# A change to a kernel

A Trainium2 kernel in raw Bass. Each change is traced through the code before it is run; then its result is given, and at the end why.

## The inputs

From the reference program:

~~~python
D_MODEL = 1024
BATCH = 1
SEQ = 128
DEPTH = 2
DEC_BATCH = 1
DEC_SEQ = 512
PAST_LEN = 128
GRID_W = 64
A_HEAD = 64
A_WIDTH = D_MODEL
A_HEADS = A_WIDTH // A_HEAD
A_DECAY_RANK = 64
A_ICLR_RANK = 64
A_GATE_RANK = 128
A_COLS = 3 * A_WIDTH + 2 * A_DECAY_RANK + 2 * A_ICLR_RANK + A_GATE_RANK
POOL_WINDOWS = (2, 4, 8, 16)
B_GROUPS = len(POOL_WINDOWS)
B_WIDTH = D_MODEL // 2
B_GROUP = B_WIDTH // B_GROUPS
C_WIDTH = D_MODEL // 2
C_CONV = 31
IN_COLS = A_COLS + B_WIDTH + 2 * C_WIDTH + 3 * D_MODEL
P_HEADS = 8
P_KEYS = 128
P_EXPERTS = P_KEYS * P_KEYS
P_QDIM = 256
P_HALF = P_QDIM // 2
P_TOPK = 16
P_CHUNK = 128
EPS = 1e-6
GN_EPS = 64e-5
LN_EPS = 1e-5
kernel_name = 'hybrid_rwkv7_pool_conformer_peer_dit'
~~~

The reference program's inputs, by name, type and shape:

~~~text
x_prompt: float32 [1, 128, 1024]
x_sample: float32 [1, 512, 1024]
state_rwkv: float32 [1, 2, 2, 16, 64, 64]
c: float32 [1, 1024]
c_ctx: float32 [1024]
ada_w: float32 [2, 1024, 6144]
ada_b: float32 [2, 6144]
norm1_g: float32 [2, 1024]
norm2_g: float32 [2, 1024]
w_in: float32 [2, 1024, 8064]
shift_mu: float32 [2, 3456]
decay_w0: float32 [2, 2, 1024]
decay_w2: float32 [2, 2, 64, 1024]
iclr_a0: float32 [2, 2, 1024]
iclr_a2: float32 [2, 2, 64, 1024]
gate_g2: float32 [2, 128, 1024]
k_k: float32 [2, 1024]
k_a: float32 [2, 1024]
r_k: float32 [2, 16, 64]
gn_g: float32 [2, 1024]
gn_b: float32 [2, 1024]
w_a_out: float32 [2, 1024, 1024]
pool_w: float32 [2, 4, 128, 128]
pool_b: float32 [2, 4, 128]
pool_scale: float32 [2, 512]
w_b_out: float32 [2, 512, 1024]
conv_w: float32 [2, 31, 512]
conv_b: float32 [2, 512]
cln_g: float32 [2, 512]
cln_b: float32 [2, 512]
w_c_out: float32 [2, 512, 1024]
w_out: float32 [2, 1024, 1024]
peer_wq: float32 [2, 1024, 2048]
peer_keys: float32 [2, 8, 2, 128, 128]
peer_u: float32 [2, 16384, 1024]
peer_v: float32 [2, 16384, 1024]
final_g: float32 [1024]
~~~

## The kernel

This version passes the check below. Parts that the changes do not touch are left out, as marked.

~~~python
from contextlib import ExitStack
import concourse.bass as bass
from concourse import mybir
F32 = mybir.dt.float32
U32 = mybir.dt.uint32
ALU = mybir.AluOpType
ACT = mybir.ActivationFunctionType
AX = mybir.AxisListType
P = 128
D = 1024
KB = D // P
LAT, CTX = 512, 128
T = LAT + CTX
TILES = T // P
LAYERS = 2
HD = 64
CH = 64
NCH, NLAT, NCTX = T // CH, LAT // CH, CTX // CH
GRID_W = 64
ROWS = LAT // GRID_W
TAPS = 31
HEADS_Q, KEYS, TOPK, EXPERTS = 8, 128, 16, 16384
SLOTS = HEADS_Q * TOPK
EPS, GN_EPS, LN_EPS = 1e-6, 64e-5, 1e-5
DECAY = 0.6065306597126334
B_R, B_K, B_V, B_LO, B_POOL, B_CONV, B_GATE = 0, 8, 16, 24, 27, 31, 39
R_ADA, R_MU, R_W0, R_A0, R_KK, R_KA = 0, 48, 75, 91, 107, 115
R_N1, R_N2, R_RK, R_GNG, R_GNB, R_PB, R_PS, R_CB, R_LG, R_LB, R_C, R_CC, R_FG = 0, 8, 16, 24, 32, 40, 44, 48, 52, 56, 60, 68, 76
SH1, SC1, GT1, SH2, SC2, GT2 = range(6)
SEGMENTS = ((0, LAT), (LAT, CTX))
# ... lines 31 to 36 stand in the diff
    def __call__(self, ins):
        self.n += 1
        ins.then_inc(self.sem, 1)
        self.eng.wait_ge(self.sem, self.n)
class Stage:
    def __init__(self, nc, name):
        self.nc, self.name, self.ctx, self.nums = nc, name, ExitStack(), []
    def sem(self, name):
        s = self.ctx.enter_context(self.nc.semaphore(f"{self.name}_{name}"))
        self.nums.append(s.num)
        return s
    def close(self):
        self.nc.all_engine_barrier()
        nums = sorted(self.nums)
        runs = [n for n in nums if n - 1 not in nums]
        for n in runs:
            end = n
            while end in nums:
                end += 1
            self.nc.gpsimd.sem_clear(range(n, end))
        self.nc.all_engine_barrier()
        self.ctx.close()
class Model:
    def __init__(self, nc, ctx, dram):
        self.nc, self.dram = nc, dram
        def sb(name, shape, dt=F32):
            return ctx.enter_context(nc.sbuf_tensor(name, shape, dt))
        self.x = sb("x", [P, KB, T])
        self.h = sb("h", [P, KB, T])
        self.ya = sb("ya", [P, KB, T])
        self.lo = sb("lo", [P, 3, T])
        self.w = sb("w", [P, WRING, KB, P])
        self.par = sb("par", [P, 3, P])
        self.mod = sb("mod", [P, 6, KB, 2])
        self.scale = sb("scale", [P, 2, KB, 2])
        self.silu_c = sb("silu_c", [P, KB, 2])
        self.ident = sb("ident", [P, P])
# ... lines 74 to 76 left out
        self.tri = sb("tri", [P, 2, P])
        self.tri1 = sb("tri1", [P, 2, P])
        self.trid = sb("trid", [P, 2, CH])
        self.reset = sb("reset", [P, NCH, CH])
# ... lines 81 to 83 left out
        self.arena = sb("arena", [P, 27008])
# ... lines 85 to 87 left out
        self.ps = [ctx.enter_context(nc.psum_tensor(f"ps{i}", [P, 1024], F32)) for i in range(4)]
        self.w_in = dram["w_in"].rearrange("l (k p) (b c) -> l b p k c", p=P, c=P)
    def bank(self, n):
        return self.ps[n // 2][:, 512 * (n % 2):512 * (n % 2) + 512]
    def take(self, *shape):
        n = 1
        for s in shape:
            n *= s
        a = self.arena[:, self.used:self.used + n]
        self.used += n
        assert self.used <= self.arena.shape[1], self.used
        if len(shape) == 2:
            a = a.rearrange("p (a b) -> p a b", b=shape[1])
        if len(shape) == 3:
            a = a.rearrange("p (a b c) -> p a b c", b=shape[1], c=shape[2])
        return a
def stage_constants(m):
# ... lines 105 to 107 left out
    with nc.Block() as block:
        @block.gpsimd
        def _(eng):
# ... lines 111 to 120 left out
            ch(eng.tensor_copy(m.ident[:, :], m.block[:, 0, :]))
            for i in range(2):
                ch(eng.tensor_copy(m.tri[:, i, :], m.block[:, 6, :]))
            ch(eng.affine_select(out=m.tri[:, 0, :], in_=m.tri[:, 0, :], compare_op=ALU.is_ge, fill=0.0,
                                 base=-1, pattern=[[1, P]], channel_multiplier=-1))
            ch(eng.affine_select(out=m.tri[:, 1, :], in_=m.tri[:, 1, :], compare_op=ALU.is_ge, fill=0.0,
# ... lines 127 to 129 left out
            for i, e in enumerate((EPS, GN_EPS, LN_EPS)):
# ... lines 131 to 134 left out
        def _(eng):
# ... lines 136 to 139 left out
            for i in range(2):
                ch(eng.tensor_tensor(m.tri1[:, i, :], m.tri[:, 1 - i, :], m.level[:, 0, :], ALU.mult))
                ch(eng.tensor_tensor(m.trid[:, i, :], m.tri[:, i, 0:CH], m.tri[:, i, CH:P], ALU.add))
                ch(eng.tensor_tensor(m.trid[:, i, :], m.trid[:, i, :], m.ident[:, 0:CH], ALU.add))
                ch(eng.tensor_tensor(m.trid[:, i, :], m.trid[:, i, :], m.ident[:, CH:P], ALU.add))
    st.close()
def stage_load_x(m):
# ... lines 147 to 151 left out
    with nc.Block() as block:
# ... lines 153 to 157 left out
        def _(eng):
            eng.wait_ge(landed, 32)
            for n in range(TILES * KB // 4):
# ... lines 161 to 163 left out
                for j in range(4):
                    mm = eng.transpose(m.bank(n % 8)[:, P * j:P * j + P], xt[:, t, P * (k0 + j):P * (k0 + j) + P],
                                       m.ident[:, :])
                mm.then_inc(turned, 1)
        @block.vector
        def _(eng):
            for n in range(TILES * KB // 4):
                t, k0 = n // 2, 4 * (n % 2)
                eng.wait_ge(turned, n + 1)
                eng.tensor_copy(m.x[:, k0:k0 + 4, P * t:P * t + P],
                                m.bank(n % 8).rearrange("p (a b) -> p a b", b=P)).then_inc(copied, 1)
    st.close()
def stage_params(m, l):
# ... lines 177 to 199 left out
    with nc.Block() as block:
        @block.sync
        def _(eng):
            for tile, r, src in loads:
                eng.dma_start(rows[r:r + src.shape[0], tile, :], src).then_inc(landed, 16)
        @block.tensor
        def _(eng):
            eng.wait_ge(landed, 16 * len(loads))
            for i, n in enumerate(sizes):
                mm = eng.transpose(m.bank(0)[:, P * i:P * i + n], rows[0:n, i, :], m.ident[0:n, 0:n])
            mm.then_inc(turned, 1)
        @block.scalar
        def _(eng):
            eng.wait_ge(copied, 1)
            for i, r in enumerate((R_C, R_CC)):
                eng.activation(t1[:, :, i], m.par[:, 1, r:r + KB], ACT.Sigmoid).then_inc(sig, 1)
        @block.vector
        def _(eng):
            ch = Chain(eng, dve)
            eng.wait_ge(turned, 1)
            for i, n in enumerate(sizes):
                ch(eng.tensor_copy(m.par[:, i, 0:n], m.bank(0)[:, P * i:P * i + n]))
            eng.sem_inc(copied, 1)
            eng.wait_ge(sig, 2)
            for i, r in enumerate((R_C, R_CC)):
                ch(eng.tensor_tensor(m.silu_c[:, :, i], t1[:, :, i], m.par[:, 1, r:r + KB], ALU.mult))
    st.close()
def stage_modulation(m, l):
# ... lines 228 to 235 left out
    with nc.Block() as block:
# ... lines 237 to 245 left out
        def _(eng):
# ... lines 247 to 257 left out
            for n in range(6 * KB):
                mm = eng.transpose(m.bank(4)[:, 2 * n:2 * n + 2], rows[0:2, n // KB, P * (n % KB):P * (n % KB) + P],
                                   m.ident[0:2, 0:2])
            mm.then_inc(turned, 1)
        @block.vector
        def _(eng):
# ... lines 264 to 271 left out
            turned_rows = m.bank(4)[:, 0:12 * KB].rearrange("p (b c) -> p b c", c=2)
            ch(eng.tensor_tensor(mod, turned_rows, m.par[:, 0, R_ADA:R_ADA + 6 * KB].unsqueeze(2).to_broadcast([P, 6 * KB, 2]), ALU.add))
            for i, (sec, r) in enumerate(((SC1, R_N1), (SC2, R_N2))):
# ... lines 275 to 281 left out
def stage_norm(m, which):
# ... lines 283 to 288 left out
    with nc.Block() as block:
        @block.scalar
        def _(eng):
# ... lines 292 to 296 left out
            for k in range(KB):
                eng.wait_ge(scaled, k + 1)
                if which == 2:
                    eng.activation(m.h[:, k, :], sq[:, k, :], ACT.Copy, scale=m.par[:, 1, R_FG + k:R_FG + k + 1])
                    continue
                for i, (c0, n) in enumerate(SEGMENTS):
# ... lines 303 to 321 left out
def shift_mix(m, ch, pad, tmp, mu, dst):
    eng = ch.eng
    n = T + 2
    ch(eng.tensor_tensor(tmp, pad[:, 0:n], pad[:, 2:n + 2], ALU.add))
    ch(eng.scalar_tensor_tensor(out=tmp, in0=tmp, scalar=0.5, in1=pad[:, 1:n + 1],
                                op0=ALU.mult, op1=ALU.subtract))
    for c0, w, off in ((0, LAT, 0), (LAT, CTX, 2)):
        ch(eng.scalar_tensor_tensor(out=dst[:, c0:c0 + w], in0=tmp[:, c0 + off:c0 + off + w], scalar=mu,
# ... lines 330 to 333 left out
def project(eng, m, psum, slot, src, blocks=range(KB)):
    for k in blocks:
        for c0, n in SEGMENTS:
            mm = eng.matmul(psum[:, c0:c0 + n], m.w[:, slot, k, :], src[:, k, c0:c0 + n],
                            start=(k == 0), stop=(k == KB - 1))
    return mm
def stage_lowrank(m, l):
# ... lines 341 to 346 left out
    with nc.Block() as block:
# ... lines 348 to 357 left out
        def _(eng):
# ... lines 359 to 363 left out
            for i, f in enumerate((ACT.Tanh, ACT.Copy, ACT.Sigmoid)):
# ... lines 365 to 368 left out
            ch = Chain(eng, dve)
            for i in range(3):
                for ins in pad_edges(eng, pad[:, i]):
                    ch(ins)
                eng.wait_ge(padded, 2 * i + 2)
                mu = m.par[:, 0, R_MU + B_LO + i:R_MU + B_LO + i + 1]
                shift_mix(m, ch, pad[:, i], tmp, mu, mix[:, i])
                eng.sem_inc(mixed, 1)
    st.close()
def stage_rwkv(m, l, hp):
    nc, d = m.nc, m.dram
    st = Stage(nc, "rwkv")
    s = st.sem
    w_land = [s(f"w{i}") for i in range(3)]
    small, projected, padded, nrm, ss_done, rooted, act = (
        s(n) for n in ("small", "projected", "padded", "kk_squared", "kk_summed", "kk_rooted", "act"))
    dve, pool, mixed, zeroed = s("dve"), s("pool"), s("mixed"), s("zeroed")
    g_done, za, sg, qe, exps = s("g_done"), s("za"), s("sigmoids"), s("qe"), s("exps")
    vbd_ready, bd_ready = s("v_ready"), s("operands_ready")
    t_dve, t_act, t_done = s("products_out_dve"), s("products_out_act"), s("products_done")
    d1, lx, lxe, ld_, lde, lte = s("inverse_start"), s("x_done"), s("x_out"), s("dd_done"), s("d_out"), s("dt_out")
    p_done, p_act, p_dve = s("post_done"), s("post_out_act"), s("post_out_dve")
    s_in, s_turned, s_set = s("state_in"), s("state_turned"), s("state_set")
    s_done, s_out, y_done, y_out = s("s_done"), s("s_out"), s("y_done"), s("y_out")
    f_turned, f_out, stored = s("final_turned"), s("final_out"), s("final_stored")
    gsum, yc_ready, gsq, groot = s("y_summed"), s("y_centred"), s("y_squared"), s("gn_rooted")
    q_ready, spread, widened = s("bonus_ready"), s("spread"), s("widened")
    m.used = 0
    par = m.take(13)
    wc = m.take(2, NCH)
    by_tok = m.take(TILES, 2)
    pad, tmp = m.take(T + 4), m.take(T + 2)
    r, k, v, nkk = (m.take(T) for _ in range(4))
    sig, q, e, a = (m.take(T) for _ in range(4))
    x1, x2, x3 = (m.take(T) for _ in range(3))
# ... lines 404 to 414 stand in the diff
    chunks = lambda t: t.rearrange("p (c t) -> p c t", t=CH)
    w2 = d["decay_w2"].rearrange("l e r (b c) -> l b (e r) c", c=P)
# ... lines 417 to 430 stand in the diff
    updates = [x for x in steps if x != (NLAT - 1, 0)]
    NS = len(updates)
    def chunk_of(e_, i, c):
        n, base = ((NLAT, 0), (NCTX, NLAT))[c]
        return base + (i if e_ == 0 else n - 1 - i)
    def state_after(e_, i, c):
        return s_raw[:, 2, :] if (i, c) == (NCTX - 1, 1) else states[:, chunk_of(e_, i + 1, c), :]
    def cols(bank, w, n=P):
        return bank[:, 0:n * w].rearrange("p (c t) -> p c t", t=n)
    def over(mask, w, n=P):
        return mask.unsqueeze(1).to_broadcast([P, w, n])
    def pre_a(eng, ch, e_):
        eng.wait_ge(sg, 2 * e_ + 1)
        ch(eng.tensor_tensor_scan(q, m.reset[:, :, :].rearrange("p c t -> p (c t)"), sig, 0.0, ALU.mult, ALU.add))
        if e_ == 1:
            ch(eng.tensor_tensor(chunks(e), chunks(q)[:, :, CH - 1:CH].to_broadcast([P, NCH, CH]), chunks(q),
                                 ALU.subtract))
            ch(eng.tensor_tensor(q, e, sig, ALU.add))
        else:
            ch(eng.tensor_tensor(e, q, sig, ALU.subtract))
        eng.sem_inc(qe, 1)
    def this_k(eng, ch, e_):
        kd = (kds, a)[e_]
        ch(eng.tensor_scalar(kd, a, par[:, 8:9], par[:, 9:10], ALU.mult, ALU.add))
        ch(eng.tensor_tensor(kd, kd, k, ALU.mult))
        if e_ == 1:
            ch(eng.tensor_tensor(kds, kds, a, ALU.add))
    def kk_a(ch):
        ch(ch.eng.tensor_tensor(sig, nkk, a, ALU.mult))
    def a_operand(eng, ch):
        for p0, p1 in heads:
            ch(eng.tensor_tensor(a_bd[p0:p1, :, p0:p1], chunks(nkk)[p0:p1], chunks(x2)[p0:p1], ALU.mult))
    def b_operand(eng, ch):
        for p0, p1 in heads:
            ch(eng.scalar_tensor_tensor(out=b_bd[p0:p1, :, p0:p1], in0=chunks(sig)[p0:p1], scalar=-1.0,
                                        in1=chunks(x3)[p0:p1], op0=ALU.mult, op1=ALU.mult))
    def k_operand(eng, ch, e_):
        eng.wait_ge(exps, 3 * (e_ + 1))
        end = CH - 1 if e_ == 0 else 0
        ch(eng.tensor_copy(wc[:, e_].unsqueeze(2), chunks(x1)[:, :, end:end + 1]))
# ... lines 471 to 477 stand in the diff
                            m.block[:, 6, :].rearrange("p (h c) -> p h c", c=HD)[:, :, 0], start=True, stop=True)
        mm.then_inc(done, 1)
    def widen(eng, ch):
        ch(eng.reciprocal(by_tok, by_tok))
        ch(eng.tensor_copy(tmp[:, 0:T].rearrange("p (t h c) -> p t h c", h=2, c=HD),
                           by_tok.unsqueeze(3).to_broadcast([P, TILES, 2, HD])))
        eng.sem_inc(spread, 1)
    def turn_wide(eng, n):
        eng.wait_ge(spread, n)
        for t in range(TILES):
            mm = eng.transpose(m.ps[0][:, P * t:P * t + P], tmp[:, P * t:P * t + P], m.ident[:, :])
        mm.then_inc(widened, 1)
    def za_product(eng, e_, i, psum):
        h0 = CH * e_
        for c0, n in SEGMENTS:
            mm = eng.matmul(psum[:, c0:c0 + n], ws[h0:h0 + CH, i, :], m.lo[h0:h0 + CH, i, c0:c0 + n],
                            start=True, stop=True)
        mm.then_inc(za, 1)
    def act_sigmoid(eng, e_, i, psum):
        eng.wait_ge(za, 2 * e_ + i + 1)
        eng.activation((sig, a)[i], psum[:, 0:T], ACT.Sigmoid, bias=par[:, 3 + 2 * i + e_:4 + 2 * i + e_])\
           .then_inc(sg, 1)
    def act_exps(eng, e_):
        eng.wait_ge(qe, e_ + 1)
        eng.activation(x2, e, ACT.Exp, scale=-DECAY).then_inc(exps, 1)
        eng.activation(x3, q, ACT.Exp, scale=DECAY).then_inc(exps, 1)
        eng.activation(x1, q, ACT.Exp, scale=-DECAY).then_inc(exps, 1)
    with nc.Block() as block:
        @block.sync
        def _(eng):
            for i, b in enumerate((B_K, B_R, B_V)):
                eng.dma_start(m.w[:, i], m.w_in[l, hp + b]).then_inc(w_land[i], 16)
            for i, t in enumerate((w2, a2, g2)):
                eng.dma_start(ws[:, i, :], t[l, hp]).then_inc(small, 16)
            eng.wait_ge(zeroed, 1)
            for e_ in range(2):
                if e_ == 1:
                    eng.wait_ge(s_set, 1)
                for i, (p0, p1) in enumerate(heads):
                    src = d["state_rwkv"][0].rearrange("l e (b i) v k -> l e i b v k", i=2)[l, e_, i, hp]
                    eng.dma_start(s_raw[p0:p1, 0, p0:p1], src).then_inc(s_in, 16)
            out = d["new_state"][0].rearrange("l e (b i) v k -> l e i b v k", i=2)
            for e_ in range(2):
                eng.wait_ge(f_out, e_ + 1)
                for i, (p0, p1) in enumerate(heads):
                    eng.dma_start(out[l, e_, i, hp], s_raw[p0:p1, 1, p0:p1]).then_inc(stored, 16)
                eng.wait_ge(stored, 32 * (e_ + 1))
        @block.gpsimd
        def _(eng):
            ch = Chain(eng, pool)
            for t in (a_bd, b_bd, k_bd, v_bd, s_raw):
                ch(eng.memset(t[0:CH, :, CH:P], 0.0))
                ch(eng.memset(t[CH:P, :, 0:CH], 0.0))
            eng.sem_inc(zeroed, 1)
        @block.tensor
        def _(eng):
            eng.wait_ge(w_land[0], 16)
            project(eng, m, m.ps[0], 0, m.h).then_inc(projected, 1)
            eng.wait_ge(small, 48)
            za_product(eng, 0, 0, m.ps[3])
            za_product(eng, 0, 1, m.ps[1])
            eng.wait_ge(w_land[1], 16)
            project(eng, m, m.ps[2], 1, m.h).then_inc(projected, 1)
            eng.wait_ge(nrm, 1)
            head_sums(eng, v, ss_done)
            eng.wait_ge(w_land[2], 16)
            eng.wait_ge(sg, 2)
            project(eng, m, m.ps[1], 2, m.h, range(0, 4))
            turn_wide(eng, 1)
            project(eng, m, m.ps[1], 2, m.h, range(4, KB)).then_inc(projected, 1)
            for c0, n in SEGMENTS:
                mm = eng.matmul(m.ps[3][:, c0:c0 + n], ws[:, 2, :], m.lo[:, 2, c0:c0 + n], start=True, stop=True)
            mm.then_inc(g_done, 1)
            eng.wait_ge(padded, 6)
            for e_ in range(2):
                eng.wait_ge(bd_ready, e_ + 1)
                if e_ == 0:
                    eng.wait_ge(rooted, 2)
# ... lines 556 to 581 stand in the diff
                            mm = eng.transpose(o, TURNED[what][0][:, c, :], m.ident[:, :])
                    mm.then_inc(t_done, 1)
                eng.wait_ge(d1, e_ + 1)
                eng.wait_ge(t_dve, out_count(e_ + 1, 0, True))
                eng.wait_ge(t_act, out_count(e_ + 1, 0, False))
                for lv in range(5):
                    n0 = 15 * e_ + 3 * lv
                    for g, (c0, w) in enumerate(GROUPS):
                        if lv > 0:
                            eng.wait_ge(lde, 12 * e_ + 3 * (lv - 1) + g + 1)
                            eng.wait_ge(lte, n0 - 3 + g + 1)
                        for j in range(w):
                            mm = eng.matmul(m.bank(g)[:, P * j:P * j + P], abt[:, c0 + j, :], dd[:, c0 + j, :],
                                            start=True, stop=True)
                        mm.then_inc(lx, 1)
                    for g, (c0, w) in enumerate(GROUPS):
                        eng.wait_ge(lxe, n0 + g + 1)
                        for j in range(w):
                            if lv < 4:
                                eng.matmul(m.bank(3 + g)[:, P * j:P * j + P], dt[:, c0 + j, :], xx[:, c0 + j, :],
                                           start=True, stop=True)
                        for j in range(w):
                            mm = eng.matmul(m.bank(g)[:, P * j:P * j + P], xx[:, c0 + j, :], dt[:, c0 + j, :],
                                            start=True, stop=True)
                        mm.then_inc(ld_, 1)
                    if e_ == 0 and lv < 2:
# ... lines 608 to 632 stand in the diff
                    eng.wait_ge(sg, 4)
                eng.transpose(m.ps[3][:, 0:P], s_raw[:, 0, :], m.ident[:, :]).then_inc(s_turned, 1)
# ... lines 635 to 641 stand in the diff
                    eng.matmul(m.bank(n % 6)[:, 0:P], k_tok[:, x, :], v_tok[:, x, :], start=False, stop=False)
                h_part(0)
                h_part(1)
                eng.wait_ge(s_set, e_ + 1)
                for i, c in steps:
                    x = chunk_of(e_, i, c)
                    if i > 0:
                        eng.wait_ge(s_out, NS * e_ + updates.index((i - 1, c)) + 1)
                    if (i, c) in updates:
                        n = updates.index((i, c))
                        eng.matmul(m.bank(n % 6)[:, 0:P], gg[:, x, :], states[:, x, :], start=False, stop=True)\
                           .then_inc(s_done, 1)
                    by = m.ps[3][:, CH * x:CH * x + CH]
                    eng.matmul(by, states[:, x, :], rt[:, x, :], start=True, stop=False)
                    eng.matmul(by, cc[:, x, :], rbt[:, x, :], start=False, stop=False)
                    mm = eng.matmul(by, v_tok[:, x, :], rkt[:, x, :], start=False, stop=True)
                    if (i, c) in updates and n + 2 < NS:
                        h_part(n + 2)
                mm.then_inc(y_done, 1)
                eng.wait_ge(s_out, NS * (e_ + 1))
                eng.transpose(m.bank(0)[:, 0:P], s_raw[:, 2, :], m.ident[:, :]).then_inc(f_turned, 1)
            eng.wait_ge(q_ready, 1)
            eng.wait_ge(f_out, 2)
            for c0, n in SEGMENTS:
                mm = eng.matmul(m.ps[2][:, c0:c0 + n], m.block[:, 6, :], x1[:, c0:c0 + n], start=True, stop=True)
            mm.then_inc(gsum, 1)
            eng.wait_ge(y_out, 2)
            for c0, n in SEGMENTS:
                mm = eng.matmul(m.ps[0][:, c0:c0 + n], m.block[:, 6, :], ys[:, c0:c0 + n], start=True, stop=True)
            mm.then_inc(gsum, 1)
            eng.wait_ge(gsq, 1)
            head_sums(eng, x2, gsum)
            turn_wide(eng, 2)
        @block.scalar
        def _(eng):
            ch = Chain(eng, act)
            def pad_in(i):
                eng.wait_ge(projected, i + 1)
                eng.wait_ge(mixed, i + 1)
                src = m.ps[(0, 2, 1)[i]]
                for c0, n, off in ((0, LAT, 1), (LAT, CTX, 3)):
                    eng.activation(pad[:, c0 + off:c0 + off + n], src[:, c0:c0 + n], ACT.Copy).then_inc(padded, 1)
            pad_in(0)
            act_sigmoid(eng, 0, 0, m.ps[3])
            act_sigmoid(eng, 0, 1, m.ps[1])
            act_exps(eng, 0)
            pad_in(1)
            eng.wait_ge(ss_done, 1)
            eng.activation(by_tok.rearrange("p t h -> p (t h)"), m.ps[0][:, 0:2 * TILES], ACT.Sqrt).then_inc(rooted, 1)
            pad_in(2)
# ... lines 692 to 701 stand in the diff
                if e_ == 0:
                    act_sigmoid(eng, 1, 0, m.ps[3])
                    act_sigmoid(eng, 1, 1, m.ps[3])
# ... lines 705 to 711 stand in the diff
                ch(eng.activation(states[:, chunk_of(e_, 0, 1), :], m.ident[:, :], ACT.Copy, scale=0.0))
                eng.sem_inc(s_set, 1)
                if e_ == 0:
                    eng.wait_ge(y_done, 1)
                    eng.activation(ys, m.ps[3][:, 0:T], ACT.Copy).then_inc(y_out, 1)
                eng.wait_ge(f_turned, e_ + 1)
                if e_ == 1:
                    eng.wait_ge(stored, 32)
                ch(eng.activation(s_raw[:, 1, :], m.bank(0)[:, 0:P], ACT.Copy))
                eng.sem_inc(f_out, 1)
            eng.wait_ge(yc_ready, 1)
            eng.activation(x2, ys, ACT.Square).then_inc(gsq, 1)
            eng.wait_ge(gsum, 3)
            eng.activation(by_tok.rearrange("p t h -> p (t h)"), m.ps[0][:, 0:2 * TILES], ACT.Sqrt, scale=1.0 / HD,
                           bias=m.eps[:, 1:2]).then_inc(groot, 1)
        @block.vector
        def _(eng):
            ch = Chain(eng, dve)
            for j, (i, r0) in enumerate(((0, R_MU), (0, R_MU + 8), (0, R_MU + 16), (0, R_W0), (0, R_W0 + 8), (0, R_A0),
                                         (0, R_A0 + 8), (0, R_KK), (0, R_KA), (1, R_RK), (1, R_GNG), (1, R_GNB))):
                j = j if j < 9 else j + 1
                ch(eng.tensor_copy(par[:, j:j + 1], m.par[:, i, bass.ds(hp + r0, 1)]))
            ch(eng.tensor_scalar(par[:, 9:10], par[:, 8:9], -1.0, 1.0, ALU.mult, ALU.add))
            for ins in pad_edges(eng, pad):
                ch(ins)
            eng.sem_inc(mixed, 1)
            eng.wait_ge(padded, 2)
            shift_mix(m, ch, pad, tmp, par[:, 1:2], k)
            eng.sem_inc(mixed, 1)
            ch(eng.tensor_scalar(nkk, k, par[:, 7:8], None, ALU.mult))
            ch(eng.tensor_tensor(v, nkk, nkk, ALU.mult))
            eng.sem_inc(nrm, 1)
            pre_a(eng, ch, 0)
            eng.wait_ge(sg, 2)
            this_k(eng, ch, 0)
            eng.wait_ge(zeroed, 1)
            k_operand(eng, ch, 0)
            eng.wait_ge(padded, 4)
            shift_mix(m, ch, pad, tmp, par[:, 0:1], r)
            eng.sem_inc(mixed, 1)
            eng.wait_ge(rooted, 1)
            ch(eng.tensor_scalar(by_tok, by_tok, 1e-12, None, ALU.max))
            widen(eng, ch)
            r_operand(eng, ch)
            eng.wait_ge(widened, 1)
            ch(eng.scalar_tensor_tensor(out=nkk, in0=nkk, scalar=-1.0, in1=m.ps[0][:, 0:T], op0=ALU.mult, op1=ALU.mult))
            kk_a(ch)
            a_operand(eng, ch)
            b_operand(eng, ch)
            eng.sem_inc(bd_ready, 1)
            eng.wait_ge(padded, 6)
            shift_mix(m, ch, pad, tmp, par[:, 2:3], v)
            for p0, p1 in heads:
# ... lines 765 to 784 stand in the diff
                        ch(eng.tensor_tensor(dt, dt, over(m.ident[:, :], NCH), ALU.add))
                        eng.sem_inc(d1, 1)
                for lv in range(5):
                    n0 = 15 * e_ + 3 * lv
                    for g, (c0, w) in enumerate(GROUPS):
                        eng.wait_ge(lx, n0 + g + 1)
                        eng.tensor_tensor(xx[:, c0:c0 + w, :], cols(m.bank(g), w), over(m.level[:, lv + 1], w), ALU.mult)\
                           .then_inc(lxe, 1)
                    for g, (c0, w) in enumerate(GROUPS):
                        eng.wait_ge(ld_, n0 + g + 1)
                        for b0, t, sem in ((3, dd, lde), (0, dt, lte)):
                            if (b0, lv) != (3, 4):
                                eng.tensor_tensor(t[:, c0:c0 + w, :], t[:, c0:c0 + w, :], cols(m.bank(b0 + g), w), ALU.add)\
                                   .then_inc(sem, 1)
                    if e_ == 0:
                        if lv == 0:
                            pre_a(eng, ch, 1)
                        if lv == 1:
                            eng.wait_ge(sg, 4)
                            kk_a(ch)
                            this_k(eng, ch, 1)
                        if lv == 2:
                            k_operand(eng, ch, 1)
# ... lines 808 to 822 stand in the diff
                    eng.tensor_scalar(state_after(e_, i, c), m.bank(n % 6)[:, 0:P], wc[:, e_, x:x + 1], None, ALU.mult)\
                       .then_inc(s_out, 1)
                eng.wait_ge(y_done, e_ + 1)
                if e_ == 0:
                    r_operand(eng, ch)
                    eng.sem_inc(bd_ready, 1)
                else:
                    eng.tensor_tensor(ys, ys, m.ps[3][:, 0:T], ALU.add).then_inc(y_out, 1)
            ch(eng.scalar_tensor_tensor(out=x1, in0=kds, scalar=par[:, 10:11], in1=r, op0=ALU.mult, op1=ALU.mult))
            eng.sem_inc(q_ready, 1)
            eng.wait_ge(gsum, 2)
            ch(eng.scalar_tensor_tensor(out=ys, in0=m.ps[0][:, 0:T], scalar=-1.0 / HD, in1=ys,
                                        op0=ALU.mult, op1=ALU.add))
            eng.sem_inc(yc_ready, 1)
            ch(eng.tensor_tensor(v, v, m.ps[2][:, 0:T], ALU.mult))
            eng.wait_ge(groot, 1)
            widen(eng, ch)
            eng.wait_ge(widened, 2)
            ch(eng.tensor_tensor(ys, ys, m.ps[0][:, 0:T], ALU.mult))
            ch(eng.tensor_scalar(ys, ys, par[:, 11:12], par[:, 12:13], ALU.mult, ALU.add))
            ch(eng.tensor_tensor(ys, ys, v, ALU.add))
            ch(eng.tensor_tensor(ys, ys, gate, ALU.mult))
            ch(eng.tensor_copy(m.ya[:, hp, :], ys))
    st.close()
def stage_branches(m, l):
    nc, d = m.nc, m.dram
    st = Stage(nc, "br")
    s = st.sem
    landed = [s(f"w{i}") for i in range(WRING)]
    pw_in, used, out_act, zeroed, edges, pooled, mixed = (
        s(n) for n in ("pool_w", "projected", "taken_out", "zeroed", "edges", "pooled", "pool_mixed"))
    dve, pool, act, gated, conv, cen, sums, sq_done, rooted, norm, sgm = (
        s(n) for n in ("dve", "pool", "act", "gated", "convolved", "centred", "sums", "squares", "rooted", "normed",
                       "sigmoids"))
    m.used = 0
    yb, yc = m.take(4, T), m.take(4, T)
# ... lines 859 to 868 left out
    cols = [B_POOL + i for i in range(4)]
    for i in range(4):
        cols += [B_CONV + 4 + i, B_CONV + i]
# ... lines 872 to 882 left out
    with nc.Block() as block:
        @block.sync
        def _(eng):
            eng.dma_start(pw, d["pool_w"].rearrange("l g c e -> l c g e")[l]).then_inc(pw_in, 16)
            for n, b in enumerate(cols):
# ... lines 888 to 903 left out
        def _(eng):
            for n in range(NPROJ):
# ... lines 906 to 909 left out
                if n != 6:
                    continue
# ... lines 912 to 934 left out
        def _(eng):
            ch = Chain(eng, act)
            eng.wait_ge(zeroed, 1)
            for n in range(NPROJ):
                eng.wait_ge(used, n + 1)
                src = m.ps[n % 3]
                if n < 4:
                    ch(eng.activation(lat(za[:, n])[:, HALO * GRID_W:(HALO + ROWS) * GRID_W], src[:, 0:LAT], ACT.Copy))
                    ch(eng.activation(ctx(za[:, n])[:, HALO:HALO + CTX], src[:, LAT:T], ACT.Copy))
                elif n % 2 == 0:
                    if n > 4:
                        eng.wait_ge(gated, (n - 4) // 2)
                    ch(eng.activation(ga, src[:, 0:T], ACT.Sigmoid))
# ... lines 948 to 959 left out
        def _(eng):
# ... lines 961 to 963 left out
            for g in range(4):
                eng.wait_ge(out_act, g + 1)
                srcs, c_src = za[:, g], cnt[:, 0]
                for j in range(g + 1):
                    sh = 1 << j
                    dst, c_dst = zb[:, j % 2], cnt[:, 1 + j % 2]
                    nl, nx = NL - (2 * sh - 1) * GRID_W, NC_ - (2 * sh - 1)
                    ch(eng.tensor_tensor(dst[:, 0:nl], srcs[:, 0:nl], srcs[:, sh * GRID_W:sh * GRID_W + nl], ALU.add))
                    ch(eng.tensor_tensor(ctx(dst)[:, 0:nx], ctx(srcs)[:, 0:nx], ctx(srcs)[:, sh:sh + nx], ALU.add))
# ... lines 973 to 975 left out
                    srcs, c_src = dst, c_dst
# ... lines 977 to 993 left out
            for g in range(4):
                eng.wait_ge(out_act, 5 + 2 * g)
                eng.wait_ge(used, 6 + 2 * g)
                src = m.ps[(5 + 2 * g) % 3]
                ch(eng.tensor_tensor(lat_u[:, :, HT:HT + GRID_W], ga[:, 0:LAT].rearrange("p (r w) -> p r w", w=GRID_W),
                                     src[:, 0:LAT].rearrange("p (r w) -> p r w", w=GRID_W), ALU.mult))
                ch(eng.tensor_tensor(ctx_u[:, HT:HT + CTX], ga[:, LAT:T], src[:, LAT:T], ALU.mult))
# ... lines 1001 to 1029 left out
def stage_merge(m, l):
# ... lines 1031 to 1039 left out
    SLOT = (0, 1, 2, 4, 3, 4)
    with nc.Block() as block:
        @block.sync
        def _(eng):
            with eng.Fori(0, KB) as db:
                for i in range(6):
                    eng.wait_ge(done, db * 6 + (i + 1))
                    if i % 2 == 0:
                        dst, src = m.w[:, SLOT[i]], m.w_in[l, db + (B_GATE + KB * (i // 2))]
                    elif i == 1:
                        dst, src = m.w[:, SLOT[i]], outs[0][l, db]
                    else:
                        dst, src = m.w[:, SLOT[i], 4 * (i // 4):4 * (i // 4) + 4], outs[i // 2][l, db]
                    eng.dma_start(dst, src).then_inc(landed[SLOT[i]], 16)
# ... lines 1054 to 1105 left out
def stage_out(m, l):
# ... lines 1107 to 1117 left out
    with nc.Block() as block:
# ... lines 1119 to 1133 left out
        def _(eng):
            eng.sem_inc(taken, 4)
            with eng.Fori(0, 2) as half:
                eng.tensor_copy(gt, m.mod[:, GT1, bass.ds(half * 4, 4), :]).then_inc(gate_in, 1)
                eng.wait_ge(gate_in, half + 1)
                for i in range(4):
                    eng.wait_ge(done, half * 4 + (i + 5))
                    for j, (c0, n) in enumerate(SEGMENTS):
# ... lines 1142 to 1150 left out
def stage_tokens_first(m, store=False):
# ... lines 1152 to 1156 left out
    with nc.Block() as block:
        @block.tensor
        def _(eng):
            for n in range(NT):
# ... lines 1161 to 1163 left out
                for j in range(4):
                    mm = eng.transpose(m.bank(n % 8)[:, P * j:P * j + P], m.h[:, k0 + j, P * t:P * t + P], m.ident[:, :])
                mm.then_inc(turned, 1)
        @block.vector
        def _(eng):
            for n in range(NT):
                t, k0 = n // 2, 4 * (n % 2)
                eng.wait_ge(turned, n + 1)
                eng.tensor_copy(rows[:, t, P * k0:P * k0 + 4 * P], m.bank(n % 8)).then_inc(copied, 1)
# ... lines 1173 to 1181 left out
def top16(ch, vals, idx, src, spare):
    eng = ch.eng
    ch(eng.max(vals[:, 0:8], src))
    ch(eng.max_index(idx[:, 0:8], vals[:, 0:8], src))
    ch(eng.match_replace(spare, vals[:, 0:8], src, -3.4028235e38))
# ... lines 1187 to 1191 left out
def stage_scores(m, l, quarter):
# ... lines 1193 to 1204 left out
    def take(eng, i):
        eng.wait_ge(s_done, i + 1)
        if i >= 2:
            eng.wait_ge(top_done, i - 1)
        eng.activation(sc[:, i % 2].rearrange("p t n -> p (t n)"), m.ps[2 + i % 2][:, 0:T], ACT.Copy).then_inc(s_out, 1)
    with nc.Block() as block:
# ... lines 1211 to 1216 left out
        def _(eng):
# ... lines 1218 to 1226 left out
            for i in range(4):
# ... lines 1228 to 1231 left out
                eng.transpose(m.ps[i % 2][:, 768:768 + P], keys[:, i, :], m.ident[:, :]).then_inc(k_done, 1)
# ... lines 1233 to 1271 left out
def select_part(ch, w, g, part, shifted, exped, softmaxed):
    eng = ch.eng
# ... lines 1274 to 1283 left out
    elif part == 1:
# ... lines 1285 to 1336 left out
def stage_retrieve(m, l):
# ... lines 1338 to 1345 left out
    before = l * (16 * TILES * SLOTS // RING)
# ... lines 1347 to 1379 left out
    def diag(eng, g, q):
        eng.wait_ge(w_done, g * QS + (q + 1))
        for i in range(SUB * q, SUB * q + SUB):
            eng.wait_ge(v_free, g * GROUP + (i + 1))
            eng.activation(dg[:, i % RING, :], m.ident[:, :], ACT.Copy, scale=wgt[:, i:i + 1]).then_inc(dg_done, 1)
    with nc.Block() as block:
# ... lines 1386 to 1449 left out
        def _(eng):
            with eng.Fori(0, TILES) as t:
# ... lines 1452 to 1465 left out
                for i in range(2):
                    eng.activation(sm[:, 512 * i:512 * i + 512], m.bank(i), ACT.Copy).then_inc(sum_out, 1)
        @block.tensor
        def _(eng):
            eng.wait_ge(zeroed, 1)
            eng.sem_inc(v_free, RING)
            with eng.Fori(0, TILES) as t:
                for i in range(2):
                    eng.matmul(m.bank(i), zero[:, 0:P], zero, start=True, stop=False)
                with eng.Fori(0, GROUPS_T) as tg:
                    g = t * GROUPS_T + tg
                    for i in range(GROUP):
# ... lines 1478 to 1480 left out
                        for j in range(2):
                            mm = eng.matmul(m.bank(j), dg[:, r, :], vb[:, r, 512 * j:512 * j + 512], start=False, stop=False)
                        mm.then_inc(v_free, 1)
                for i in range(2):
                    mm = eng.matmul(m.bank(i), zero[:, 0:P], zero, start=False, stop=True)
                mm.then_inc(summed, 1)
                eng.wait_ge(sum_out, t * 2 + 2)
                for k in range(KB):
                    mm = eng.transpose(m.ps[1][:, P * k:P * k + P], sm[:, P * k:P * k + P], m.ident[:, :])
# ... lines 1490 to 1515 left out
def kernel(**inputs):
# ... lines 1517 to 1529 left out
    return tuple(r.results[0][name] for name, _ in _OUTS)
~~~

## The check

Each version is built for the chip and then run in the instruction-level simulator with its race detector on. The run must end, and the outputs must be finite and agree with the reference within bounds. A version can fail by a data race, a semaphore race, a deadlock, NaN or inf, wrong values, a read of memory that it has not written, or a refusal by the build. The simulator fills memory that was never written with NaN and refuses most reads of bytes that still belong to an earlier tile.

## Change 1, to the kernel above

~~~diff
--- before.py
+++ after.py
@@ -31,6 +31,7 @@
 WRING = 5
 RING = 8
 GROUPS = ((0, 4), (4, 4), (8, 2))
+PAIRS = tuple((c, 2) for c in range(0, NCH, 2))
 class Chain:
     def __init__(self, eng, sem):
         self.eng, self.sem, self.n = eng, sem, 0
@@ -404,11 +405,12 @@
     free_w = m.w[:, 3:5].rearrange("p s k c -> p (s k c)")
     kds, ys, gate = (free_w[:, T * i:T * i + T] for i in range(3))
     ws = m.take(3, P)
-    a_bd, b_bd, k_bd, v_bd = (m.take(NCH, P) for _ in range(4))
-    rt = m.take(NCH, CH)
-    a_tok, b_tok, k_tok, v_tok = (m.take(NCH, P) for _ in range(4))
+    ar, b_rb = m.take(NCH, P + CH), m.take(NCH, P + CH)
+    a_bd, rt, b_tok, rbt = ar[:, :, 0:P], ar[:, :, P:], b_rb[:, :, 0:P], b_rb[:, :, P:]
+    b_bd, k_bd, v_bd = (m.take(NCH, P) for _ in range(3))
+    a_tok, k_tok, v_tok = (m.take(NCH, P) for _ in range(3))
     akt, dd, dt, abt = (m.take(NCH, P) for _ in range(4))
-    rbt, rkt = m.take(NCH, CH), m.take(NCH, CH)
+    rkt = m.take(NCH, CH)
     s_raw = m.take(3, P)
     xx = v_bd
     yy, cc, gg, states = dd, akt, xx, abt
@@ -417,14 +419,14 @@
     a2 = d["iclr_a2"].rearrange("l e r (b c) -> l b (e r) c", c=P)
     g2 = d["gate_g2"].rearrange("l r (b c) -> l b r c", c=P)
     heads = ((0, CH), (CH, P))
-    BY_DVE = {"abt", "ab", "akt", "rbt", "rkt"}
+    BY_DVE = {"b_ar": 2, "ab": 1, "k_ar": 2}
     TURNED = {"a_tok": (a_bd, a_tok), "b_tok": (b_bd, b_tok), "k_tok": (k_bd, k_tok), "v_tok": (v_bd, v_tok)}
     def products(e_):
-        names = ("abt", "ab", "akt") + (("v_tok",) if e_ == 0 else ()) + ("a_tok", "b_tok", "k_tok", "rbt", "rkt", "akv")
-        return [(w, g) for w in names for g in range(3)]
+        names = ("b_ar", "ab", "k_ar") + (("v_tok",) if e_ == 0 else ()) + ("a_tok", "b_tok", "k_tok", "akv")
+        return [(w, c0, n) for w in names for c0, n in (PAIRS if w in ("b_ar", "k_ar") else GROUPS)]
     def out_count(e_, n, by_dve):
-        return sum((w in BY_DVE) == by_dve for i in range(e_) for w, _ in products(i)) + \
-            sum((w in BY_DVE) == by_dve for w, _ in products(e_)[:n])
+        ps = [x[0] for i in range(e_) for x in products(i)] + [x[0] for x in products(e_)[:n]]
+        return sum(BY_DVE[w] if by_dve else 1 for w in ps if (w in BY_DVE) == by_dve)
     def done_count(e_):
         return sum(len(products(i)) for i in range(e_))
     steps = [(i, c) for i in range(NLAT) for c in ((0, 1) if i < NCTX else (0,))]
@@ -471,7 +473,7 @@
         for p0, p1 in heads:
             ch(eng.tensor_tensor(k_bd[p0:p1, :, p0:p1], chunks((kds, a)[e_])[p0:p1], chunks(x3)[p0:p1], ALU.mult))
     def r_operand(eng, ch):
-        ch(eng.tensor_tensor(rt.rearrange("p c t -> p (c t)"), r, x1, ALU.mult))
+        ch(eng.tensor_tensor(rt, chunks(r), chunks(x1), ALU.mult))
     def head_sums(eng, src, done):
         for t in range(TILES):
             mm = eng.matmul(m.ps[0][:, 2 * t:2 * t + 2], src[:, P * t:P * t + P],
@@ -556,26 +558,24 @@
                 else:
                     eng.wait_ge(f_out, 1)
                     eng.wait_ge(y_out, 1)
-                for n, (what, g) in enumerate(products(e_)):
+                for n, (what, c0, w) in enumerate(products(e_)):
                     if n >= 8:
                         eng.wait_ge(t_dve, out_count(e_, n - 7, True))
                         eng.wait_ge(t_act, out_count(e_, n - 7, False))
-                    c0, w = GROUPS[g]
-                    if (what, g) == ("v_tok", 0):
+                    if what == "akv":
+                        eng.wait_ge(t_dve, out_count(e_ + 1, 0, True))
+                    if (what, c0) == ("v_tok", 0):
                         eng.wait_ge(vbd_ready, 1)
+                    width = P + CH if what in ("b_ar", "k_ar") else P
                     for j in range(w):
                         c = c0 + j
-                        if what in ("rbt", "rkt"):
-                            mm = eng.matmul(m.bank(n % 8)[:, CH * j:CH * j + CH], (b_bd if what == "rbt" else k_bd)[:, c, :],
-                                            rt[:, c, :], start=True, stop=True)
-                            continue
-                        o = m.bank(n % 8)[:, P * j:P * j + P]
-                        if what == "abt":
-                            mm = eng.matmul(o, b_bd[:, c, :], a_bd[:, c, :], start=True, stop=True)
+                        o = m.bank(n % 8)[:, width * j:width * j + width]
+                        if what == "b_ar":
+                            mm = eng.matmul(o, b_bd[:, c, :], ar[:, c, :], start=True, stop=True)
                         elif what == "ab":
                             mm = eng.matmul(o, a_bd[:, c, :], b_bd[:, c, :], start=True, stop=True)
-                        elif what == "akt":
-                            mm = eng.matmul(o, k_bd[:, c, :], a_bd[:, c, :], start=True, stop=True)
+                        elif what == "k_ar":
+                            mm = eng.matmul(o, k_bd[:, c, :], ar[:, c, :], start=True, stop=True)
                         elif what == "akv":
                             mm = eng.matmul(o, akt[:, c, :], v_tok[:, c, :], start=True, stop=True)
                         else:
@@ -608,25 +608,21 @@
                         if lv == 1:
                             eng.wait_ge(sg, 3)
                         za_product(eng, 1, lv, m.ps[3])
-                for n, (what, g) in enumerate([(x, g) for x in ("yy", "cc", "gg", "rr") for g in range(3)]):
-                    c0, w = GROUPS[g]
+                for n, (what, c0, w) in enumerate([("yy", *g) for g in GROUPS] + [("cc", *g) for g in GROUPS]
+                                                  + [("gr", *g) for g in PAIRS]):
                     if what == "yy":
-                        eng.wait_ge(lte, 15 * e_ + 12 + g + 1)
-                    if what == "gg":
-                        eng.wait_ge(p_act, 6 * e_ + g + 1)
-                    if what == "rr":
-                        eng.wait_ge(p_act, 6 * e_ + 3 + g + 1)
+                        eng.wait_ge(lte, 15 * e_ + 12 + n + 1)
+                    if what == "gr":
+                        eng.wait_ge(p_act, 6 * e_ + n - 5)
+                    width = P + CH if what == "gr" else P
                     for j in range(w):
-                        c, o = c0 + j, m.bank(n % 6)[:, P * j:P * j + P]
+                        c, o = c0 + j, m.bank(n % 6)[:, width * j:width * j + width]
                         if what == "yy":
                             mm = eng.matmul(o, dt[:, c, :], a_tok[:, c, :], start=True, stop=True)
                         elif what == "cc":
                             mm = eng.matmul(o, dt[:, c, :], akt[:, c, :], start=True, stop=True)
-                        elif what == "gg":
-                            mm = eng.matmul(o, yy[:, c, :], b_tok[:, c, :], start=True, stop=True)
                         else:
-                            mm = eng.matmul(m.bank(n % 6)[:, CH * j:CH * j + CH], yy[:, c, :], rbt[:, c, :],
-                                            start=True, stop=True)
+                            mm = eng.matmul(o, yy[:, c, :], b_rb[:, c, :], start=True, stop=True)
                     mm.then_inc(p_done, 1)
                 eng.wait_ge(s_in, 32 * (e_ + 1))
                 if e_ == 0:
@@ -635,7 +631,7 @@
                 def h_part(n):
                     x = chunk_of(e_, *updates[n])
                     if n < 6:
-                        eng.wait_ge(p_dve, 6 * e_ + 6)
+                        eng.wait_ge(p_dve, 10 * (e_ + 1))
                     else:
                         eng.wait_ge(s_out, NS * e_ + n - 5)
                     eng.matmul(m.bank(n % 6)[:, 0:P], b_tok[:, x, :], cc[:, x, :], start=True, stop=False)
@@ -692,10 +688,9 @@
             eng.wait_ge(g_done, 1)
             eng.activation(gate, m.ps[3][:, 0:T], ACT.Copy).then_inc(rooted, 1)
             for e_ in range(2):
-                for n, (what, g) in enumerate(products(e_)):
+                for n, (what, c0, w) in enumerate(products(e_)):
                     if what in BY_DVE:
                         continue
-                    c0, w = GROUPS[g]
                     eng.wait_ge(t_done, done_count(e_) + n + 1)
                     dst = akt if what == "akv" else TURNED[what][1]
                     eng.activation(dst[:, c0:c0 + w, :], cols(m.bank(n % 8), w), ACT.Copy).then_inc(t_act, 1)
@@ -705,7 +700,7 @@
                     act_exps(eng, 1)
                 for n in range(6):
                     c0, w = GROUPS[n % 3]
-                    eng.wait_ge(p_done, 12 * e_ + n + 1)
+                    eng.wait_ge(p_done, 11 * e_ + n + 1)
                     eng.activation((yy, cc)[n // 3][:, c0:c0 + w, :], cols(m.bank(n), w), ACT.Copy).then_inc(p_act, 1)
                 eng.wait_ge(s_turned, e_ + 1)
                 ch(eng.activation(states[:, chunk_of(e_, 0, 0), :], m.ps[3][:, 0:P], ACT.Copy))
@@ -765,20 +760,21 @@
                 ch(eng.tensor_copy(v_bd[p0:p1, :, p0:p1], chunks(v)[p0:p1]))
             eng.sem_inc(vbd_ready, 1)
             for e_ in range(2):
-                for n, (what, g) in enumerate(products(e_)):
+                for n, (what, c0, w) in enumerate(products(e_)):
                     if what not in BY_DVE:
                         continue
-                    c0, w = GROUPS[g]
                     eng.wait_ge(t_done, done_count(e_) + n + 1)
-                    if what in ("rbt", "rkt"):
-                        src, mask = cols(m.bank(n % 8), w, CH), over(m.trid[:, e_], w, CH)
-                        dst = (rbt if what == "rbt" else rkt)[:, c0:c0 + w, :]
+                    if what == "ab":
+                        eng.tensor_tensor(dd[:, c0:c0 + w, :], cols(m.bank(n % 8), w), over(m.tri1[:, e_], w), ALU.mult)\
+                           .then_inc(t_dve, 1)
                     else:
-                        src = cols(m.bank(n % 8), w)
-                        dst = {"abt": abt, "ab": dd, "akt": akt}[what][:, c0:c0 + w, :]
-                        mask = over(m.tri1[:, e_] if what == "ab" else m.tri[:, e_], w)
-                    eng.tensor_tensor(dst, src, mask, ALU.mult).then_inc(t_dve, 1)
-                    if (what, g) == ("ab", 2):
+                        to_a, to_r = ((abt, rbt), (akt, rkt))[what == "k_ar"]
+                        src = cols(m.bank(n % 8), w, P + CH)
+                        eng.tensor_tensor(to_a[:, c0:c0 + w, :], src[:, :, 0:P], over(m.tri[:, e_], w), ALU.mult)\
+                           .then_inc(t_dve, 1)
+                        eng.tensor_tensor(to_r[:, c0:c0 + w, :], src[:, :, P:], over(m.trid[:, e_], w, CH), ALU.mult)\
+                           .then_inc(t_dve, 1)
+                    if (what, c0) == ("ab", GROUPS[2][0]):
                         eng.wait_ge(t_dve, out_count(e_, n + 1, True))
                         ch(eng.tensor_tensor(dd, dd, over(m.ident[:, :], NCH), ALU.add))
                         ch(eng.tensor_tensor(dt, abt, over(m.level[:, 0], NCH), ALU.mult))
@@ -808,15 +804,11 @@
                         if lv == 3:
                             a_operand(eng, ch)
                             b_operand(eng, ch)
-                for n in range(6, 12):
-                    c0, w = GROUPS[n % 3]
-                    eng.wait_ge(p_done, 12 * e_ + n + 1)
-                    if n < 9:
-                        eng.tensor_tensor(gg[:, c0:c0 + w, :], cols(m.bank(n % 6), w), over(m.ident[:, :], w), ALU.add)\
-                           .then_inc(p_dve, 1)
-                    else:
-                        eng.tensor_tensor(rt[:, c0:c0 + w, :], rt[:, c0:c0 + w, :], cols(m.bank(n % 6), w, CH), ALU.add)\
-                           .then_inc(p_dve, 1)
+                for n, (c0, w) in enumerate(PAIRS):
+                    eng.wait_ge(p_done, 11 * e_ + n + 7)
+                    src = cols(m.bank(n), w, P + CH)
+                    eng.tensor_tensor(gg[:, c0:c0 + w, :], src[:, :, 0:P], over(m.ident[:, :], w), ALU.add).then_inc(p_dve, 1)
+                    eng.tensor_tensor(rt[:, c0:c0 + w, :], rt[:, c0:c0 + w, :], src[:, :, P:], ALU.add).then_inc(p_dve, 1)
                 for n, (i, c) in enumerate(updates):
                     x = chunk_of(e_, i, c)
                     eng.wait_ge(s_done, NS * e_ + n + 1)
~~~

### Trace

1. Hunks in order.
 - `PAIRS`: with NCH = 10 it is (0,2),(2,2),(4,2),(6,2),(8,2).
 - Buffers: `ar` and `b_rb`, each [P,10,192], hold `a_bd|rt` and `b_tok|rbt`. `b_bd`, `k_bd`, `v_bd`, `a_tok`, `k_tok`, `v_tok`, `rkt` are taken separately.
 - `BY_DVE`, `products`, `out_count`: fused `b_ar`, `k_ar` over PAIRS, weight 2 on `t_dve`.
 - `r_operand`: 3-D view of `rt`.
 - PE products: `ar` as 192-wide moving operand, banks n % 8, extra wait before `akv`.
 - PE post products: `yy`, `cc`, then fused `gr`, banks n % 6, semaphores `p_act`, `p_done`.
 - `h_part`: waits `p_dve` 10*(e_+1).
 - ACT: product loop, `p_done` base 11.
 - DVE products: two ops per fused bank.
 - DVE post: two ops per pair, `gg` and `rt`, `p_dve`.

2. Space and views. Before: eight [10,128] tiles plus `rt`, `rbt`, `rkt` of [10,64]. After: two [10,192], then six of [10,128] and one `rkt`, with the four others untouched. Elements moved: 2·1920 = 2·1280 + 2·640, so the total is unchanged. The memset loop over `a_bd` now steps 192 per chunk and zeroes the off-diagonal halves without touching `rt`. `r_operand` writes `rt` from `chunks(r)`, `chunks(x1)`, all [P,10,64]. Closed.

3. Is `ar` complete before `b_ar`? For e_=0, DVE runs `r_operand(eng, ch)`, then `a_operand`, `b_operand`, then `eng.sem_inc(bd_ready, 1)`; PE waits `bd_ready` e_+1. For e_=1, `a_operand` ran at lv 3, and `r_operand` precedes the second `bd_ready`. `a_bd` is rewritten at lv 3 only after `lx` increments, which follow the products on PE; the Trainium skill says matmuls start and complete in program order. Closed by the `bd_ready` wait.

4. Product banks. Each fused output is 192 columns at 0 and 192, so 384 of 512 fp32: inside one bank. Both use start=True and nothing accumulates across them, so clearing bits is harmless. Masks: `tri` for `abt` and `akt`, `tri1` for `ab`, `trid` for `rbt` and `rkt`, as before. DVE has one PSUM input and SBUF masks.

5. Counts. e_=0: 5+3+5+3+3+3+3+3 = 28 products; e_=1: 25. `t_dve` per e_: 10+3+10 = 23; `t_act`: 15 then 12. At n=8 PE waits out_count(e_,1,True) = 2 more, meaning both reads of bank 0 are done. For n=12, the first 5 are covered, 10 reads. At "ab" c0=8, n=7, DVE waits 13 = 10+3, so all `abt` and `dd` are landed before `dt`. DVE then goes on to `k_ar`, which needs only `t_done`, so the extra `akv` wait on 23 (or 46) can be met: no cycle.

6. `akv` reads `akt` and `v_tok`. `akt` comes from the full `t_dve` wait. `v_tok` is products 13–15, and `akv` starts at n=25, waiting for the first 18: covered. ACT rewrites `akt` per group after that group's `t_done`. In e_=1, `v_tok` is kept. Before the levels PE waits for all `t_dve` and `t_act`, so `b_rb` is full before `gr`. Closed.

7. Post products. n=0–2 is `yy`, 3–5 `cc`, 6–10 `gr` in banks 0–4, so 11 `p_done` per e_. ACT waits 11e_+1..6, DVE waits 11e_+7..11 and reads `m.bank(n)`, n=0..4: bases agree. `gr` waits `p_act` 6e_+n-5: 1,2,3,4,5. Is `yy` ready? n=6,7 read chunks 0–3 (group 0, count 1); n=8,9 read chunks 4–7 (group 1, count 2; waits 3,4); n=10 reads chunks 8,9 (group 2, count 3; waits 5). Is the bank free? Bank n-6 was read by ACT at index n-6, count n-5: exact. Both close for `gr` itself.

8. The removed waits went further. The old `rr` waited `6 * e_ + 3 + g + 1`, up to 6e_+6. The new maximum is 6e_+5. The sixth ACT output is `cc` group (8,2) out of bank 5. Who on PE now waits for that before reading `cc` chunks 8 and 9?

9. Reader: `h_part` issues `eng.matmul(m.bank(n % 6)[:, 0:P], b_tok[:, x, :], cc[:, x, :], ...)`. `steps` starts (0,0),(0,1), both in `updates`. `h_part(0)` has x=0. `h_part(1)` has (0,1), so c=1, base 8: x=8 for e_=0, and 8+1 = 9 for e_=1. So `h_part(1)` reads exactly the chunks of the sixth ACT output.

10. Every wait between `cc` and `h_part(1)`:
 - `gr`: `p_act` at most 6e_+5.
 - `eng.wait_ge(s_in, 32 * (e_ + 1))`: a DMA; its e_=1 part follows `s_set` 1 only, which says nothing of ACT's e_=1 outputs.
 - `eng.wait_ge(sg, 4)`, e_=0: those sigmoids stand on ACT before the `for n in range(6)` loop.
 - `eng.wait_ge(p_dve, 10 * (e_ + 1))`: DVE's ten ops wait on `p_done` 11e_+7..11, which PE raised after `p_act` 6e_+5. DVE waits on no `p_act`.
 - `eng.wait_ge(s_set, e_ + 1)`, which would follow the sixth ACT output, stands after `h_part(0)` and `h_part(1)`.
 So no chain orders ACT's write of `cc[:, 8:10, :]` before PE's read. The sixth activation itself waits only for `p_done` 11e_+6, and the engines run independently. In likely timing ACT finishes earlier, so values may come out right, but the order is missing.

11. Bank 5 itself: `h_part(5)` writes it, but it is issued inside the step loop, after `s_set`, and ACT reaches that increment after its sixth output in a strict FIFO with the chained `states` copies. Later `cc` reads for `by` also stand after `s_set`. Only `h_part(1)` is exposed.

12. Remaining places. `gg` (= `v_bd` = `xx`) is written after `p_done` that follows the last `xx` reads. `rt` in place: the updated `rt` is read by PE only after `p_dve` 10. `h_part` for n<6 needs banks 0–4 emptied: 10 outputs cover it. `rbt` and `b_tok` of e_=1 are written after `t_done` of e_=1, past all e_=0 PE reads. No fault.

13. Weighing: layout, masks, counts and banks hold, and no wait is unreachable. One access is unordered on every schedule: `h_part(1)` reading `cc` chunk 8 against ACT's sixth output, first met at e_=0 of the first head pair. With the race detector on, a data race in SBUF is the expected first failure; wrong values are less likely because ACT normally wins.

Verdict before the run: it fails with a data race (chance of passing: 8 in 100).

### Result

The version failed with a data race.

~~~text
RaceCondition: Single-core race (core 0)
READ(arena) without proper synchronization with prior op WRITE(arena) which is Activation instruction #75, but this READ is only synchronized with Activation instructions through #74.
Prior Instruction I-2068 : ACT Activation wait:S[rwkv_post_done]>=6 out=[dt.float32@arena_set+21297:[[27008, 128], [1, 256]]] in=[dt.float32@ps2_set+512:[[1024, 128], [1, 256]], 0, 1, 0] func=ActivationFunctionType.Copy  update:S[rwkv_post_out_act]++1
Current Instruction I-1492 :  PE Matmult wait:S[rwkv_post_out_dve]>=10 out=[dt.float32@ps0_set+512:[[1024, 128], [1, 128]]] in=[dt.float32@arena_set+21297:[[27008, 128], [1, 128]], dt.float32@arena_set+12209:[[27008, 128], [1, 128]]] start_tensor_calc=True stop_tensor_calc=False tile_size=(128, 128) tile_position=(0, 0) 
~~~

## Trying a fix

Steps 8 to 10 found this fault. The write is ACT's sixth output, `cc` chunks 8 and 9 from bank 5 (`ps2_set+512`). The read is `h_part(1)` into bank 1 (`ps0_set+512`), holding only `post_out_dve` >= 10. It needs `p_act` at 6 * (e_ + 1).

~~~diff
--- before.py
+++ after.py
@@ -638,4 +638,5 @@
                     eng.matmul(m.bank(n % 6)[:, 0:P], k_tok[:, x, :], v_tok[:, x, :], start=False, stop=False)
                 h_part(0)
+                eng.wait_ge(p_act, 6 * (e_ + 1))
                 h_part(1)
                 eng.wait_ge(s_set, e_ + 1)
~~~

ACT raises `p_act` six times per direction, so 6 and 12 cover its `cc` output for chunks 8 and 9. That output needs only `p_done` 11 * e_ + 6, raised earlier on PE, so no cycle arises. `h_part(0)` reads `cc` chunk 0, covered by the `gr` waits. No space or other count changes. The remaining risk is a fault later in the stage or in the second direction, which the first stop hid; the recounted bases agree there. Chance of passing: 93 in 100.

The patched version passed the check.

The run confirms that the one wait closes the race, in both directions, and that no second fault was hidden; the patched version was not run on a chip. It cures the fault. It gives up only the overlap of `h_part(1)` with the sixth copy, which was the race. A wait for six at the last `gr` product would also do, earlier than needed. The forecast's "reads `cc` chunk 0" holds at `e_` 0; at `e_` 1 it is chunk 7, which the `gr` waits cover too.

## Why change 1 failed

Before the change the `rr` products protected these lines: `eng.wait_ge(p_act, 6 * e_ + 3 + g + 1)` reached 6e_+6 on PE ahead of `h_part`. A count on `p_dve` cannot stand in for it, since it carries ACT only as far as PE had waited before the products that DVE reads. That rule comes from the message and the code. The Trainium skill's architecture page says that engines synchronize only through semaphores and calls unsynced access a real hazard, so a chip could read stale `cc`; that was not run.

The trace in hindsight. The trace's forecast was right. Step 10 decided it, listing every wait between `cc` and `h_part(1)` and finding none that reaches the sixth ACT output; step 9 had fixed the chunk as 8, which the address 21297 bears out. Recounted: 28 and 25 products, 23 `t_dve` per direction, 15 and 12 `t_act`, 11 `p_done`, `gr` waits on `p_act` from 6e_+1 to 6e_+5. One statement is too wide: step 9's "`h_part(0)` has x=0" holds at `e_` 0 only. At `e_` 1 `chunk_of` gives 7, in the fifth ACT output, which the `gr` wait of 6e_+5 covers, so the conclusion stands. The message settles the doubt in step 8 and the placement at `e_` 0. Step 13's remark that ACT normally wins is a guess about timing that no run on a chip tested. The patched version adds only the missing wait, and its pass supports the closings of the banks, masks and remaining counts in the simulator.

To carry over. When fused products replace ones that waited on a semaphore, take the highest count the old waits reached and check each later reader on that engine that relied on it; here the last `p_act` count fell from 6 to 5.
